# A change to a kernel

A Trainium2 kernel in raw Bass for eight cores. Each change is traced through the code before it is run; then its result is given, and at the end why.

## The inputs

From the reference program:

~~~python
D_MODEL = 1024
BATCH = 4
SEQ = 8192
DEPTH = 1
N_META = 16
GLA_HEADS = 4
GLA_DK = D_MODEL // 2
GLA_DV = D_MODEL
GLA_DKH = GLA_DK // GLA_HEADS
GLA_DVH = GLA_DV // GLA_HEADS
GLA_RANK = 16
GATE_TAU = 16.0
CHUNK = 64
META_PAD = CHUNK - N_META
CONF_CH = D_MODEL
CONF_K = 31
D_FF = 2816
FFN_K = 3
IN_WIDTHS = (GLA_DK, GLA_DK, GLA_DV, GLA_DV, GLA_RANK, 2 * CONF_CH, D_MODEL, D_MODEL)
N_IN = sum(IN_WIDTHS)
RMS_EPS = 1e-6
LN_EPS = 1e-5
def setup_inputs(seed: int = 0) -> dict:
    key = jax.random.key(seed)
    ks = jax.random.split(key, 24)
    nrm = lambda k, shape, s: jax.random.normal(k, shape, jnp.float32) * s
    return {
        "x": nrm(ks[0], (BATCH, SEQ, D_MODEL), 1.0),
        "meta_tokens": nrm(ks[1], (N_META, D_MODEL), 1.0),
        "norm_mix_g": 1.0 + nrm(ks[2], (DEPTH, D_MODEL), 0.02),
        "w_in": nrm(ks[3], (DEPTH, D_MODEL, N_IN), D_MODEL ** -0.5),
        "w_alpha_up": nrm(ks[4], (DEPTH, GLA_RANK, GLA_DK), GLA_RANK ** -0.5),
        "b_alpha": nrm(ks[5], (DEPTH, GLA_DK), 0.1),
        "gla_norm_g": 1.0 + nrm(ks[6], (DEPTH, GLA_DV), 0.02),
        "w_gla_o": nrm(ks[7], (DEPTH, GLA_DV, D_MODEL), GLA_DV ** -0.5),
        "conf_dw_w": nrm(ks[8], (DEPTH, CONF_K, CONF_CH), CONF_K ** -0.5),
        "conf_dw_b": nrm(ks[9], (DEPTH, CONF_CH), 0.02),
        "conf_ln_g": 1.0 + nrm(ks[10], (DEPTH, CONF_CH), 0.02),
        "conf_ln_b": nrm(ks[11], (DEPTH, CONF_CH), 0.02),
        "w_conf_o": nrm(ks[12], (DEPTH, CONF_CH, D_MODEL), CONF_CH ** -0.5),
        "w_out": nrm(ks[13], (DEPTH, D_MODEL, D_MODEL), D_MODEL ** -0.5),
        "norm_ffn_g": 1.0 + nrm(ks[14], (DEPTH, D_MODEL), 0.02),
        "w_up": nrm(ks[15], (DEPTH, D_MODEL, 2 * D_FF), D_MODEL ** -0.5),
        "ffn_dw_w": nrm(ks[16], (DEPTH, FFN_K, D_FF), FFN_K ** -0.5),
        "ffn_dw_b": nrm(ks[17], (DEPTH, D_FF), 0.02),
        "w_down": nrm(ks[18], (DEPTH, D_FF, D_MODEL), D_FF ** -0.5),
        "final_norm_g": 1.0 + nrm(ks[19], (D_MODEL,), 0.02),
    }
~~~

## The kernel

This version passes the check below. Parts that the changes do not touch are left out, as marked.

~~~python
import numpy as np
from contextlib import ExitStack
import concourse.bass as bass
import concourse.mybir as mybir
from concourse.bass_utils import run_bass_kernel_spmd
F32 = mybir.dt.float32
BF16 = mybir.dt.bfloat16
AF = mybir.ActivationFunctionType
ALU = mybir.AluOpType
D = 1024
NB = 3
TTM = NB * 128
# ... lines 13 to 17 left out
NR = 3 * NFQ
MR = NR // 2
# ... lines 20 to 23 left out
NPSUM = 8
PB = 4
PT = PB * 128
R_FG, R_G1, R_GG, R_CB, R_LG, R_LB, R_G2, R_CW, R_BA, R_FF = 0, 1, 2, 3, 4, 5, 6, 7, 38, 39
NROW = 64
# ... lines 29 to 32 left out
class Banks:
# ... lines 34 to 38 left out
    def take(self, *name, hold=False):
        while self.nxt in self.held:
            self.nxt = (self.nxt + 1) % NPSUM
        b = self.nxt
        self.nxt = (b + 1) % NPSUM
        if hold:
            self.held.add(b)
        u = Bank(b, self.count[b])
        self.count[b] += 1
        self.at[name] = u
        return u
    def free(self, u):
        self.held.discard(u.b)
def build_program(npre_blocks, nfull_blocks):
    nc = bass.Bass("TRN2", target_bir_lowering=False)
    dt = lambda name, shape, dtype, kind: nc.dram_tensor(name, shape, dtype, kind=kind).ap()
    xp = dt("xp", [max(npre_blocks, 1) * 128, D], F32, "ExternalInput")
# ... lines 56 to 71 left out
    ti_d = dt("conv_ti", [MR + 2, 256], F32, "ExternalInput")
    tw_d = dt("conv_tw", [NROW, NR], F32, "ExternalInput")
    identf_d = dt("identf", [128, 128], F32, "ExternalInput")
    mask_d = dt("cmask", [128, 128], F32, "ExternalInput")
# ... lines 76 to 124 left out
    assert npre_blocks % PB == 0 and nfull_blocks % NB == 0
    NPT = npre_blocks // PB
# ... lines 127 to 133 left out
    with ExitStack() as stack:
        sb = lambda name, shape, dtype: stack.enter_context(nc.sbuf_tensor(name, shape, dtype))
        sem = lambda name: stack.enter_context(nc.semaphore(name))
# ... lines 137 to 141 left out
        colv = sb("colv", [128, 8, NROW], F32)
# ... lines 143 to 148 left out
        Ti = sb("Ti", [MR + 2, 2, 128], BF16)
        WT = sb("WT", [MR, 2, D], F32)
# ... lines 151 to 155 left out
        with ExitStack() as pre:
            psbuf = lambda name, shape, dtype: pre.enter_context(nc.sbuf_tensor(name, shape, dtype))
            px = [psbuf(f"px{i}", [128, PB, D], F32) for i in range(2)]
            pxn = [psbuf(f"pxn{i}", [128, PB, D], BF16) for i in range(4)]
            pF = psbuf("pF", [128, 8, PT], BF16)
# ... lines 161 to 163 left out
            pkt = psbuf("pkt", [128, 4, PT], BF16)
            pkT = psbuf("pkT", [128, PB, 512], BF16)
            pae = psbuf("pae", [128, 4, PT], F32)
            pcum = psbuf("pcum", [128, 4, PT], F32)
            palr = psbuf("palr", [16, PT], BF16)
            pone = psbuf("pone", [128, PT], F32)
            pnb = psbuf("pnb", [128, 2, 4], F32)
            identf = psbuf("identf_s", [128, 128], F32)
            maskt = psbuf("maskt", [128, 128], F32)
            Tw = psbuf("Tw", [NROW, NR], F32)
# ... lines 174 to 176 left out
        Mb = pxn[NPT % 4]
# ... lines 178 to 188 left out
        Yb = [sb(f"Yb{i}", [MR + 2, 2, D], BF16) for i in range(2)]
# ... lines 190 to 206 left out
        psb = [stack.enter_context(nc.psum_tensor(f"ps{i}", [128, 512], F32)) for i in range(NPSUM)]
        filled = [sem(f"filled{i}") for i in range(NPSUM)]
        drained = [sem(f"drained{i}") for i in range(NPSUM)]
        piece_in = [sem(f"piece_in{i}") for i in range(NSLOT)]
        half_read = sem("half_read")
        cast_done = [sem(f"cast_done{i}") for i in range(ncast)]
        wau_in = sem("wau_in")
        cst_in = sem("cst_in")
        mask_in = sem("mask_in")
        fg_in = sem("fg_in")
        rows_zero = sem("rows_zero")
        identb_done = sem("identb_done")
        misc_done = sem("misc_done")
        mask4_done = sem("mask4_done")
        ones_done = sem("ones_done")
# ... lines 222 to 227 stand in the diff
        pscan_done = sem("pscan_done")
        pnb_done = sem("pnb_done")
        pw_done = sem("pw_done")
        Sbf0_done = sem("Sbf0_done")
        negb_done = sem("negb_done")
        trow_in = sem("trow_in")
        tab_in = sem("tab_in")
        blo_done = sem("blo_done")
        bias_kept = sem("bias_kept")
        bias_in = sem("bias_in")
        c0_done = sem("c0_done")
        x_in = [sem(f"x_in{i}") for i in range(2)]
        y_out = [sem(f"y_out{i}") for i in range(2)]
        x_sw = [sem(f"x_sw{i}") for i in range(2)]
# ... lines 242 to 273 left out
        U = P.at
# ... lines 275 to 282 left out
            return kt[:, m - 20, :]
        def cv(c, r_):
            return colv[:, c, r_:r_ + 1]
        def ffv(m, v_):
            s_, c = divmod(m, 8)
            return cv(c, R_FF + v_ * 3 + s_)
        vecs = hb[1]
        vrows = [(r_, 1, D, vin[nm][:, :]) for r_, nm in
                 [(R_G1, "norm_mix_g"), (R_GG, "gla_norm_g"), (R_CB, "conf_dw_b"), (R_LG, "conf_ln_g"),
                  (R_LB, "conf_ln_b"), (R_G2, "norm_ffn_g")]]
        vrows.append((R_CW, CK, D, cdw[:, :]))
        vrows.append((R_BA, 1, 512, vin["b_alpha"][:, :]))
        for v_ in range(4):
            src = fdw[v_:v_ + 1, :] if v_ < 3 else vin["ffn_dw_b"][:, :]
# ... lines 297 to 303 stand in the diff
        def empty(*name):
            u = U[name]
            return drained[u.b], u.n + 1
        def S_new(blk, h):
            return (S_done, 2 * blk + h // 2 + 1) if h % 2 == 0 else empty('dS', blk, h // 2)
        def prefix_over():
            return full('S', 3)
        def tensor_program(pe):
            seq = {'i': 0}
            def piece(name):
                i = seq['i']
                assert order[i] == pid[name], (name, i)
                seq['i'] = i + 1
                _, k, j = pieces[pid[name]]
                pe.wait_ge(piece_in[i % NSLOT], 16 * (i // NSLOT + 1))
                return wsl[i % NSLOT][:, 0:k * j].rearrange("p (k j) -> p k j", k=k)
            def take(*name, hold=False):
                u = P.take(*name, hold=hold)
                if u.n:
                    pe.wait_ge(drained[u.b], u.n)
                return u
            def wait_drained(*name):
                u = U[name]
                pe.wait_ge(drained[u.b], u.n + 1)
            def ws_matmul(u, wp, jc, src, TT):
                for k in range(8):
                    ins = pe.matmul(psb[u.b][:, 0:TT], wp[:, k, jc * 128:(jc + 1) * 128], src[:, k, 0:TT],
                                    start=(k == 0), stop=(k == 7))
                ins.then_inc(filled[u.b], 1)
            def ws_piece_done(u):
                piece_free.append((filled[u.b], u.n + 1))
            halves = {'n': 0}
            def as_group(tag, g, names, srcf, nb, nks):
                us = [take(*tag, b, hold=True) for b in range(nb)]
                kbase = 0
                for pi, nm in enumerate(names):
# ... lines 340 to 342 left out
                    for b in range(nb):
                        for kk in range(nk):
                            kc = kbase + kk
                            src = srcf(kc, b)
                            ins = pe.matmul(psb[us[b].b][:, 0:512], src[:, b * 128:(b + 1) * 128], wp[:, kk, :],
                                            start=(kc == 0), stop=(last and kk == nk - 1))
                        if last:
                            ins.then_inc(filled[us[b].b], 1)
                    if last:
                        piece_free.append((filled[us[-1].b], us[-1].n + 1))
# ... lines 353 to 359 left out
            def transposes(tag, g, nb, ready, rows=xn):
                pe.wait_ge(*ready)
                for cp in range(4):
                    u = take(tag, g, cp)
# ... lines 364 to 368 left out
                    ins.then_inc(filled[u.b], 1)
            def alpha_proj(g, TT):
                wp = piece('alr')
                u = take('alr', g)
# ... lines 373 to 377 left out
                ins.then_inc(filled[u.b], 1)
                ws_piece_done(u)
                wait_drained('alr', g)
                for h in range(4):
                    u = take('z', g, h)
                    pe.matmul(psb[u.b][:, 0:TT], wau[:, h * 128:(h + 1) * 128], alr_sb[:, 0:TT],
                              start=True, stop=True).then_inc(filled[u.b], 1)
            def k_proj(g, TT):
                for i in range(2):
                    wp = piece(('k', i))
                    for jc in range(2):
                        u = take('k', g, 2 * i + jc)
# ... lines 390 to 394 left out
            def kT_block(g, b):
                blk = NB * g + b
                u = take('kT', blk)
# ... lines 398 to 400 left out
                        wait_drained('k', g, h)
                for h in range(4):
                    ins = pe.transpose(pst[:, h * 128:(h + 1) * 128], kt[:, h, b * 128:(b + 1) * 128], identb[:, :])
                ins.then_inc(filled[u.b], 1)
            def state_block(g, b):
                blk = NB * g + b
                for hp in range(2):
                    u = take('dS', blk, hp)
                    if hp == 0:
                        wait_drained('kT', blk)
                        wait_drained('v', g, 0, b)
                        wait_drained('v', g, 1, b)
                    for hh in range(2):
                        h = 2 * hp + hh
                        ins = pe.matmul(psb[u.b][:, hh * 256:(hh + 1) * 256], kTs[:, b, h * 128:(h + 1) * 128],
                                        vt[:, b, h * 256:(h + 1) * 256], start=True, stop=True)
                    ins.then_inc(filled[u.b], 1)
            pe.wait_ge(cst_in, CST)
            for c in range(8):
# ... lines 420 to 431 stand in the diff
                else:
                    for h in range(4):
                        for n_ in range(2):
                            wait_drained('pM', NPT - 1, h, n_)
                for cp in range(4):
                    u = take('ptr', i, cp)
                    pst = psb[u.b][:, :].bitcast(BF16)
                    for c in (2 * cp, 2 * cp + 1):
                        for b in range(PB):
                            o_ = (c % 2) * PT + b * 128
                            ins = pe.transpose(pst[:, o_:o_ + 128], pxn[i % 4][:, b, c * 128:(c + 1) * 128], identb[:, :])
                    ins.then_inc(filled[u.b], 1)
            def p_alr(i):
                u = take('palr', i)
# ... lines 446 to 451 left out
                ins.then_inc(filled[u.b], 1)
            def p_z(i):
# ... lines 454 to 456 left out
                for h in range(4):
                    u = take('pz', i, h)
                    pe.matmul(psb[u.b][:, :], wau[:, h * 128:(h + 1) * 128], palr[:, :],
                              start=True, stop=True).then_inc(filled[u.b], 1)
            def p_k(i):
                for h in range(4):
                    u = take('pk', i, h)
# ... lines 464 to 466 left out
                    ins.then_inc(filled[u.b], 1)
            def p_kT(i):
                for h in range(4):
                    wait_drained('pk', i, h)
                for b in range(PB):
                    u = take('pkT', i, b)
# ... lines 473 to 475 left out
                    ins.then_inc(filled[u.b], 1)
            def p_M(i, half):
                if half == 0:
                    for b in range(PB):
                        wait_drained('pkT', i, b)
                for h in (2 * half, 2 * half + 1):
                    for n_ in range(2):
                        u = take('pM', i, h, n_)
                        for b in range(PB):
                            ins = pe.matmul(psb[u.b][:, :], pkT[:, b, h * 128:(h + 1) * 128],
                                            pxn[i % 4][:, b, n_ * 512:(n_ + 1) * 512], start=(b == 0), stop=(b == PB - 1))
                        ins.then_inc(filled[u.b], 1)
            def p_state():
                for gg in range(2):
                    us = [take('S', 2 * gg + hh, hold=True) for hh in range(2)]
                    if gg == 0:
                        for cp in range(4):
                            wait_drained('ptr', NPT, cp)
                    for kh in range(2):
                        wp = piece(('v', gg, kh))
                        for hh in range(2):
                            h = 2 * gg + hh
                            for kk in range(4):
                                kc = 4 * kh + kk
                                ins = pe.matmul(psb[us[hh].b][:, 0:256], pF[:, kc, h * 128:(h + 1) * 128],
                                                wp[:, kk, hh * 256:(hh + 1) * 256], start=(kc == 0), stop=(kc == 7))
                            if kh == 1:
                                ins.then_inc(filled[us[hh].b], 1)
                        if kh == 0:
                            ins.then_inc(half_read, 1)
                            halves['n'] += 1
                            piece_free.append((half_read, halves['n']))
                        else:
                            piece_free.append((filled[us[1].b], us[1].n + 1))
                    for u in us:
                        P.free(u)
            p_transposes(0)
# ... lines 513 to 519 stand in the diff
                    p_transposes(i + 1)
                    p_alr(i + 1)
                p_kT(i)
                p_M(i, 0)
            p_M(NPT - 1, 1)
            def head_transposes(ti):
                transposes('tru', ti, NB, (xn_done, 2 * NB * ti + NB))
            for ti in range(NFULL):
                g = ti
                TT = TTM
                if ti == 0:
                    head_transposes(0)
                    p_transposes(NPT)
                    p_state()
                    alpha_proj(0, TT)
                k_proj(g, TT)
                for i in range(2):
                    wp = piece(('q', i))
                    for jc in range(2):
                        u = take('q', g, 2 * i + jc)
# ... lines 540 to 546 left out
                def gates(nm, pieces_of):
                    for i in pieces_of:
                        wp = piece((nm, i))
                        for jc in range(2):
                            u = take(nm, g, 2 * i + jc)
                            ws_matmul(u, wp, jc, Fm[0], TT)
                        ws_piece_done(u)
                def gla_scores(b):
                    sl = slice(b * 128, (b + 1) * 128)
                    u = take('sc', g, b)
# ... lines 557 to 563 left out
                    ins.then_inc(filled[u.b], 1)
                def gla_out(b):
                    sl = slice(b * 128, (b + 1) * 128)
                    blk = NB * g + b
                    us = [take('o', blk, 0, hold=True), take('o', blk, 1, hold=True)]
# ... lines 569 to 572 left out
                    for h in range(4):
# ... lines 574 to 578 left out
                        if h % 2 == 1:
                            ins.then_inc(filled[u.b], 1)
# ... lines 581 to 583 left out
                def conv_to(b):
# ... lines 585 to 588 left out
                    for m in range(2):
                        for n_ in range(2):
                            u = take('cf', blk, m, n_)
# ... lines 592 to 594 left out
                            rows = slice(m * MR, (m + 1) * MR)
                            pe.matmul(psb[u.b][0:MR, :], Td[:, 0, rows], cb[:, blk % 4, cols], start=True, stop=False)
                            pe.matmul(psb[u.b][0:MR, :], Td[:, 1, rows], cb[:, (blk + 3) % 4, cols], start=False,
                                      stop=True).then_inc(filled[u.b], 1)
                def conv_from(b):
# ... lines 600 to 602 left out
                    for n_ in range(2):
                        u = take('cy', blk, n_)
# ... lines 605 to 608 left out
                        pe.matmul(psb[u.b][:, :], Ti[0:MR, 1, :], Yb[blk % 2][0:MR, 1, cols], start=False,
                                  stop=True).then_inc(filled[u.b], 1)
# ... lines 611 to 636 left out
                transposes('ctr', g, NB, (drained[u.b], u.n + 1), xc)
                for i in range(4):
                    wp = piece(('go', i))
                    for jc in range(2):
                        u = take('go', g, 2 * i + jc)
# ... lines 642 to 646 left out
                for i in range(4):
                    wp = piece(('co', i))
                    for jc in range(2):
                        u = take('co', g, 2 * i + jc)
# ... lines 651 to 662 left out
                for i in range(11):
# ... lines 664 to 668 left out
                    for jc in range(2):
                        u = take('ua', g, 2 * i + jc, hold=True)
# ... lines 671 to 674 left out
                    for jc in range(2):
                        u = take('ub', g, 2 * i + jc)
# ... lines 677 to 690 left out
        def scalar_program(act):
# ... lines 692 to 709 left out
            def evict_transposes(tag, g, nb, grow, dst):
                n_ = nb * 128
                for cp in (0, 2):
                    u = U[tag, g, cp]
                    pst = psb[u.b][:, :].bitcast(BF16)
                    act.activation(out=dst[:, 2 * cp, 0:n_], in_=pst[:, 0:n_], func=AF.Copy,
                                   scale=cv(2 * cp, grow))._wait_ge(*full(tag, g, cp))
                    act.activation(out=dst[:, 2 * cp + 1, 0:n_], in_=pst[:, TTM:TTM + n_], func=AF.Copy,
                                   scale=cv(2 * cp + 1, grow)).then_inc(drained[u.b], 1)
            def alpha(g, TT, nb, every):
                u = U['alr', g]
                act.activation(out=alr_sb[:, 0:TT], in_=psb[u.b][0:16, 0:TT],
                               func=AF.Copy)._wait_ge(*full('alr', g)).then_inc(drained[u.b], 1)
                for h in range(4):
# ... lines 724 to 726 left out
                    act.activation(out=a_e[:, h % 3, 0:TT], in_=psb[u.b][:, 0:TT], func=AF.Exp, scale=-1.0,
                                   bias=negb[:, h:h + 1])._wait_ge(*full('z', g, h)).then_inc(drained[u.b], 1)
# ... lines 729 to 731 left out
                        act.activation(out=ebt[:, h, 0:TT], in_=a_B[:, h % 2, 0:TT], func=AF.Exp,
                                       scale=-1.0 / 16)._wait_ge(scan_done, 4 * g + h + 1).then_inc(eb_done, 1)
                    else:
                        for b in range(nb):
                            c_ = b * 128 + 127
                            ins = act.activation(out=ebt[:, h, c_:c_ + 1], in_=a_B[:, h % 2, c_:c_ + 1],
                                                 func=AF.Exp, scale=-1.0 / 16)
                            if b == 0:
                                ins._wait_ge(scan_done, 4 * g + h + 1)
                        ins.then_inc(eb_done, 1)
                    act.activation(out=enbt[:, h, 0:TT], in_=a_B[:, h % 2, 0:TT], func=AF.Exp,
                                   scale=1.0 / 16).then_inc(enb_done, 1)
            def kT_evict(g, b):
                blk = NB * g + b
# ... lines 746 to 760 stand in the diff
                    n['ss'] += 1
            def p_rstd(i):
                if i >= 2:
                    act.wait_ge(pxn_done, PB * (i - 1))
                rstd_chain(PB, D, RMS_EPS, 4 * (i % 2))
            def p_softplus(i):
                for h in range(4):
                    u = U['pz', i, h]
                    if i:
                        act.wait_ge(*empty('pk', i - 1, h))
                    act.activation(out=pae[:, h, :], in_=psb[u.b][:, :], func=AF.Exp, scale=-1.0,
                                   bias=negb[:, h:h + 1])._wait_ge(*full('pz', i, h)).then_inc(drained[u.b], 1)
                    act.activation(out=pae[:, h, :], in_=pae[:, h, :], func=AF.Ln,
                                   bias=1.0)._wait_ge(*empty('pz', i, h)).then_inc(psp_ln, 1)
# ... lines 775 to 778 left out
            def p_evict_transposes(i):
                for cp in (0, 2):
                    u = U['ptr', i, cp]
                    pst = psb[u.b][:, :].bitcast(BF16)
                    act.activation(out=pF[:, 2 * cp, :], in_=pst[:, 0:PT], func=AF.Copy,
                                   scale=cv(2 * cp, R_G1))._wait_ge(*full('ptr', i, cp))
                    act.activation(out=pF[:, 2 * cp + 1, :], in_=pst[:, PT:2 * PT], func=AF.Copy,
                                   scale=cv(2 * cp + 1, R_G1)).then_inc(drained[u.b], 1)
            def p_evict_alr(i):
                u = U['palr', i]
                act.activation(out=palr[:, :], in_=psb[u.b][0:16, :],
                               func=AF.Copy)._wait_ge(*full('palr', i)).then_inc(drained[u.b], 1)
            def p_evict_kT(i):
                for b in range(PB):
                    u = U['pkT', i, b]
                    act.activation(out=pkT[:, b, :], in_=psb[u.b][:, :].bitcast(BF16)[:, 0:512],
                                   func=AF.Copy)._wait_ge(*full('pkT', i, b)).then_inc(drained[u.b], 1)
            def head_norm(ti):
                g = ti
                H = hb[g % 2]
                def ready(b):
                    if b == 0 and ti:
                        act.wait_ge(*full('tru2', g - 1, 3))
                    return (x_in[g % 2], 16) if g < 2 else (x_sw[g % 2], 16 * (g // 2))
                squares(H, lambda b: xn[:, b, :], NB, ready)
                rstd_chain(NB, D, RMS_EPS)
                scale_rows(H, NB)
            for i in range(2):
# ... lines 807 to 812 stand in the diff
                p_softplus(i)
                p_weights(i)
                if i + 2 < NPT:
                    p_squares(i + 2, (0, 1))
                if i + 1 < NPT:
                    p_evict_transposes(i + 1)
                    p_evict_alr(i + 1)
                p_evict_kT(i)
                if i + 2 < NPT:
                    p_squares(i + 2, (2, 3))
                    p_rstd(i + 2)
            head_norm(0)
            evict_transposes('tru', 0, NB, R_G1, Fm[0])
            p_evict_transposes(NPT)
            for h in range(4):
                u = U['S', h]
                act.activation(out=Sbf[:, h, :], in_=psb[u.b][:, 0:256],
                               func=AF.Copy)._wait_ge(*full('S', h)).then_inc(Sbf0_done, 1)
            for ti in range(NFULL):
# ... lines 832 to 836 left out
                for gg in range(2):
                    for b in range(NB):
                        u = U['v', g, gg, b]
                        act.activation(out=vt[:, b, gg * 512:(gg + 1) * 512], in_=psb[u.b][:, 0:512],
                                       func=AF.Copy)._wait_ge(*full('v', g, gg, b)).then_inc(drained[u.b], 1)
                def r_evict(gg):
                    for b in range(NB):
                        u = U['r', g, gg, b]
                        act.activation(out=rs[:, b, gg * 512:(gg + 1) * 512], in_=psb[u.b][:, 0:512],
                                       func=AF.Silu)._wait_ge(*full('r', g, gg, b)).then_inc(drained[u.b], 1)
                def c2_evict(gg):
                    for b in range(NB):
                        u = U['c2', g, gg, b]
                        act.activation(out=sigc[:, gg, b, :], in_=psb[u.b][:, 0:512],
                                       func=AF.Sigmoid)._wait_ge(*full('c2', g, gg, b)).then_inc(drained[u.b], 1)
                def gla_norm(b):
                    blk = NB * g + b
                    for h in range(4):
                        if h % 2 == 0:
                            act.wait_ge(*full('o', blk, h // 2))
# ... lines 857 to 878 left out
                def gate_evict(nm, sg, cs):
                    for c in cs:
                        u = U[nm, g, c]
                        act.activation(out=sg[:, c, 0:TT], in_=psb[u.b][:, 0:TT],
                                       func=AF.Sigmoid)._wait_ge(*full(nm, g, c)).then_inc(drained[u.b], 1)
# ... lines 884 to 906 left out
                for cp in range(4):
                    u = U['ctr', g, cp]
                    pst = psb[u.b][:, :].bitcast(BF16)
                    for cc in range(2):
# ... lines 911 to 913 left out
                        if cc == 0:
                            ins._wait_ge(*full('ctr', g, cp))
                        else:
                            ins.then_inc(drained[u.b], 1)
# ... lines 918 to 934 left out
                def ff_tap2(m):
                    if NFC * ti + m >= 3:
                        act.wait_ge(silu_done, NFC * ti + m - 2)
                    act.activation(out=a_e[:, m % 3, 0:TT], in_=psb[U['ua', g, m].b][:, 2:2 + TT], func=AF.Identity,
                                   scale=ffv(m, 2), bias=ffv(m, 3))._wait_ge(*full('ua', g, m)).then_inc(tap2_done, 1)
# ... lines 940 to 950 left out
                    act.wait_ge(u2_tail, ti + 1)
                if ti + 1 < NFULL:
                    evict_transposes('tru', g + 1, NB, R_G1, Fm[0])
                    alpha(g + 1, TT, NB, True)
                squares(H, lambda b: rs[:, b, :], NB, lambda b: empty('dn', g, 1, b))
                rstd_chain(NB, D, RMS_EPS)
        def vector_program(dve):
            n = {'rstd': 0}
            dve.memset(vecs[0:NROW, 0, :], 0.0).then_inc(rows_zero, 1)
            dve.memset(pone[:, :], 1.0)
            dve.memset(pnb[:, :, :], 0.0)
            dve.memset(elast[:, :], 1.0)
            dve.memset(Fh[:, :, 0:2], 0.0).then_inc(zeros_done, 1)
            for c in range(8):
# ... lines 965 to 975 stand in the diff
            dve.wait_ge(zeros_done, 1)
            def evict_transposes(tag, g, nb, grow, dst):
                n_ = nb * 128
                for cp in (1, 3):
                    u = U[tag, g, cp]
                    pst = psb[u.b][:, :].bitcast(BF16)
                    dve.tensor_scalar(dst[:, 2 * cp, 0:n_], pst[:, 0:n_], cv(2 * cp, grow), None,
                                      ALU.mult)._wait_ge(*full(tag, g, cp))
                    dve.tensor_scalar(dst[:, 2 * cp + 1, 0:n_], pst[:, TTM:TTM + n_], cv(2 * cp + 1, grow), None,
                                      ALU.mult).then_inc(drained[u.b], 1)
            def scans(g, TT):
                for h in range(4):
                    if 4 * g + h >= 2:
                        dve.wait_ge(enb_done, 4 * g + h - 1)
                    dve.tensor_tensor_scan(a_B[:, h % 2, 0:TT], rmask[:, 0:TT], a_e[:, h % 3, 0:TT], 0.0,
                                           ALU.mult, ALU.add)._wait_ge(sp_ln, 4 * g + h + 1).then_inc(scan_done, 1)
            def k_evict(g, TT):
                for h in range(4):
                    u = U['k', g, h]
                    dve.wait_ge(enb_done, 4 * g + h + 1)
                    dve.tensor_tensor(kt[:, h, 0:TT], psb[u.b][:, 0:TT], enbt[:, h, 0:TT],
                                      ALU.mult)._wait_ge(*full('k', g, h)).then_inc(drained[u.b], 1)
            def state_block(g, b):
                blk = NB * g + b
                for hp in range(2):
                    u = U['dS', blk, hp]
                    for hh in range(2):
# ... lines 1003 to 1008 left out
                        if hh == 0:
                            ins._wait_ge(*full('dS', blk, hp)).then_inc(S_done, 1)
                        else:
                            ins.then_inc(drained[u.b], 1)
            def p_scans(i):
# ... lines 1014 to 1020 left out
                dve.scalar_tensor_tensor(pnb[:, i % 2, :], pcum[:, :, PT - 1], -1.0 / 16, pnb[:, (i + 1) % 2, :],
                                         ALU.mult, ALU.add)._wait_ge(pscan_done, 4 * i + 4).then_inc(pnb_done, 1)
            def p_gather(i, half):
                for h in (2 * half, 2 * half + 1):
                    for n_ in range(2):
# ... lines 1026 to 1031 left out
                        else:
                            to = M32 if i < NPT - 1 else Mb
                            ins = dve.tensor_tensor(to[:, h, cols], psb[u.b][:, :], M32[:, h, cols], ALU.add)
                        ins._wait_ge(*full('pM', i, h, n_)).then_inc(drained[u.b], 1)
            def p_decayed_k(i):
                for h in range(4):
                    u = U['pk', i, h]
                    dve.wait_ge(pw_done, 4 * i + h + 1)
                    dve.tensor_tensor(pkt[:, h, :], psb[u.b][:, :], pae[:, h, :],
                                      ALU.mult)._wait_ge(*full('pk', i, h)).then_inc(drained[u.b], 1)
            def p_evict_transposes(i):
                for cp in (1, 3):
                    u = U['ptr', i, cp]
                    pst = psb[u.b][:, :].bitcast(BF16)
                    dve.tensor_scalar(pF[:, 2 * cp, :], pst[:, 0:PT], cv(2 * cp, R_G1), None,
                                      ALU.mult)._wait_ge(*full('ptr', i, cp))
                    dve.tensor_scalar(pF[:, 2 * cp + 1, :], pst[:, PT:2 * PT], cv(2 * cp + 1, R_G1), None,
                                      ALU.mult).then_inc(drained[u.b], 1)
            p_evict_transposes(0)
            dve.wait_ge(mask_in, 16)
            for h in range(4):
                dve.tensor_copy(mask4[:, h * 128:(h + 1) * 128], maskt[:, :]).then_inc(mask4_done, 1)
            for i in range(NPT):
# ... lines 1055 to 1060 stand in the diff
                p_gather(i, 0)
            p_gather(NPT - 1, 1)
            evict_transposes('tru', 0, NB, R_G1, Fm[0])
            p_evict_transposes(NPT)
            for h in range(4):
                u = U['S', h]
                dve.wait_ge(Sbf0_done, h + 1)
                dve.tensor_copy(S32[:, h, :], psb[u.b][:, 0:256]).then_inc(drained[u.b], 1)
            dve.memset(cb[:, 3, :], 0.0).then_inc(c0_done, 1)
            dve.memset(rmask[:, :], 1.0).then_inc(misc_done, 1)
            dve.wait_ge(misc_done, 1)
            for b in range(NB):
                dve.memset(rmask[:, b * 128:b * 128 + 1], 0.0).then_inc(misc_done, 1)
            dve.wait_ge(misc_done, 1 + NB)
            for ti in range(NFULL):
# ... lines 1076 to 1078 left out
                base = NPT + 1 + ti * 3
# ... lines 1080 to 1082 left out
                for h in range(4):
                    u = U['q', g, h]
                    dve.wait_ge(eb_done, 4 * g + h + 1)
                    dve.scalar_tensor_tensor(qt[:, h, 0:TT], psb[u.b][:, 0:TT], 128.0 ** -0.5, ebt[:, h, 0:TT],
                                             ALU.mult, ALU.mult)._wait_ge(*full('q', g, h)).then_inc(drained[u.b], 1)
                def masked(b):
                    u = U['sc', g, b]
                    dve.tensor_tensor(sTs[:, b, :], psb[u.b][:, 0:512], mask4[:, :],
                                      ALU.mult)._wait_ge(*full('sc', g, b)).then_inc(drained[u.b], 1)
# ... lines 1092 to 1097 left out
                def gla_gate(b):
                    blk = NB * g + b
                    for hp in range(2):
# ... lines 1101 to 1103 left out
                        dve.tensor_tensor(orr[:, b, cols], psb[u.b][:, :], rs[:, b, cols], ALU.mult)._wait_ge(
                            gsq_done, 4 * blk + 2 * hp + 2).then_inc(drained[u.b], 1)
                def gated(gg):
                    for b in range(NB):
                        u = U['c1', g, gg, b]
                        dve.wait_ge(*empty('c2', g, gg, b))
                        dve.tensor_tensor(cb[:, (NB * g + b) % 4, gg * 512:(gg + 1) * 512], psb[u.b][:, 0:512],
                                          sigc[:, gg, b, :], ALU.mult)._wait_ge(*full('c1', g, gg, b)).then_inc(
                                              drained[u.b], 1)
                def product(b):
                    blk = NB * g + b
                    if blk >= 2:
                        dve.wait_ge(*full('cy', blk - 2, 1))
                    elif b == 0:
                        dve.wait_ge(bias_in, 32)
                    for m in range(2):
                        for n_ in range(2):
                            u = U['cf', blk, m, n_]
                            cols = slice(n_ * 512, (n_ + 1) * 512)
                            dve.tensor_tensor(Yb[blk % 2][0:MR, m, cols], psb[u.b][0:MR, :], WT[:, m, cols],
                                              ALU.mult)._wait_ge(*full('cf', blk, m, n_)).then_inc(drained[u.b], 1)
                def moments(b):
                    blk = NB * g + b
                    for n_ in range(2):
                        dve.bn_stats(bns[:, b, n_, :], psb[U['cy', blk, n_].b][:, :])._wait_ge(
                            *full('cy', blk, n_)).then_inc(bns_done, 1)
                    dve.bn_aggr(mv[:, b, :], bns[:, b, :, :].rearrange("p a c -> p (a c)"))._wait_ge(
                        bns_done, 2 * blk + 2).then_inc(mv_done, 1)
                def normed(b):
                    blk = NB * g + b
                    for n_ in range(2):
                        u = U['cy', blk, n_]
                        dve.tensor_scalar(xc[:, b, n_ * 512:(n_ + 1) * 512], psb[u.b][:, :], mv[:, b, 0:1],
                                          lnr[:, b:b + 1], ALU.subtract, ALU.mult)._wait_ge(
                                              lnr_done, blk + 1).then_inc(drained[u.b], 1)
# ... lines 1139 to 1156 left out
                for m in range(8):
                    u = U['go', g, m]
                    dve.tensor_tensor(sg1[:, m, 0:TT], psb[u.b][:, 0:TT], sg1[:, m, 0:TT],
                                      ALU.mult)._wait_ge(*full('go', g, m)).then_inc(drained[u.b], 1)
                for m in range(8):
# ... lines 1162 to 1164 left out
                    dve.tensor_tensor(mtmp[:, m % 2, 0:TT], psb[u.b][:, 0:TT], sg2[:, m, 0:TT],
                                      ALU.mult)._wait_ge(*full('co', g, m)).then_inc(drained[u.b], 1)
                for gg in range(2):
                    for b in range(NB):
                        u = U['wo', g, gg, b]
                        dve.tensor_tensor(H[:, b, gg * 512:(gg + 1) * 512], psb[u.b][:, 0:512],
                                          H[:, b, gg * 512:(gg + 1) * 512],
                                          ALU.add)._wait_ge(*full('wo', g, gg, b)).then_inc(drained[u.b], 1)
# ... lines 1173 to 1177 left out
                def ff_taps(m):
# ... lines 1179 to 1183 left out
                    dve.scalar_tensor_tensor(A_, psb[ua.b][:, 0:TT], ffv(m, 0), A_, ALU.mult,
                                             ALU.add)._wait_ge(ff_done, n_ + 1).then_inc(drained[ua.b], 1)
                def ff_gate(m):
                    ub = U['ub', g, m]
                    dve.wait_ge(*full('ub', g, m))
                    dve.tensor_tensor(actT(m)[:, 0:TT], psb[ub.b][:, 0:TT], a_B[:, m % 2, 0:TT],
                                      ALU.mult)._wait_ge(silu_done, NFC * ti + m + 1).then_inc(drained[ub.b], 1)
# ... lines 1191 to 1198 left out
                for gg in range(2):
                    for b in range(NB):
                        u = U['dn', g, gg, b]
                        dve.tensor_tensor(H[:, b, gg * 512:(gg + 1) * 512], psb[u.b][:, 0:512],
                                          H[:, b, gg * 512:(gg + 1) * 512],
                                          ALU.add)._wait_ge(*full('dn', g, gg, b)).then_inc(drained[u.b], 1)
# ... lines 1205 to 1212 left out
        def gpsimd_program(pool):
            pool.dma_start(out=wau[:, :], in_=w_au[:, :]).then_inc(wau_in, 16)
            pool.dma_start(out=Td[:, :, :], in_=tf_d.rearrange("p (a r) -> p a r", a=2)).then_inc(tab_in, 16)
            pool.dma_start(out=Ti[:, :, :], in_=ti_d.rearrange("p (a r) -> p a r", a=2)).then_inc(tab_in, 16)
            def cast(gi):
                for p_i, (src, k, j) in enumerate(pieces):
                    if cast_group[p_i] == gi:
                        pool.dma_start(out=wsc[p_i][:, 0:k * j].rearrange("p (k j) -> p k j", k=k),
                                       in_=src).then_inc(cast_done[gi], 16)
            def p_scale(i):
                for b in range(PB):
                    c_ = 4 * (i % 2) + b
                    ins = pool.tensor_scalar(pxn[i % 4][:, b, :], px[i % 2][:, b, :], st_r[:, c_:c_ + 1], 0.0, ALU.mult,
                                             ALU.add)
                    if b == 0:
# ... lines 1228 to 1235 stand in the diff
            p_scale(1)
            for i in range(NPT):
                if i + 2 < NPT:
                    p_scale(i + 2)
                cast(i + 3)
            for gi in range(NPT + 3, ncast):
                cast(gi)
            pool.wait_ge(*prefix_over())
            for ti in range(NFULL):
                g = ti
                TT = TTM
                pool.wait_ge(grstd_done, ti + 1)
                for h in range(4):
                    ins = pool.tensor_scalar(xn[:, 2, h * 256:(h + 1) * 256], orr[:, 2, h * 256:(h + 1) * 256],
# ... lines 1250 to 1256 left out
                pool.tensor_scalar(xn[:, 2, :], hb[g % 2][:, 2, :], st_r[:, 2:3], 0.0, ALU.mult, ALU.add)._wait_ge(
                    rstd_done, NPT + 1 + ti * 3 + 1).then_inc(xn_done, 1)
                pool.tensor_copy(Fh[:, :, 0:2], Fh[:, :, TT:TT + 2])._wait_ge(
                    *full('ua', g, NFC - 1)).then_inc(u2_tail, 1)
# ... lines 1261 to 1267 left out
        def sync_program(sp):
            st = {'i': 0}
            def stream(upto):
                while st['i'] < min(upto, len(order)):
                    i = st['i']
                    p = order[i]
                    n_ = pieces[p][1] * pieces[p][2]
                    if i < 5 + NP:
                        sp.wait_ge(cast_done[cast_group[p]], cast_total[cast_group[p]])
                    if i >= NSLOT:
                        s_, v_ = piece_free[i - NSLOT]
                        sp.wait_ge(s_, v_)
                    sp.dma_start(out=wsl[i % NSLOT][:, 0:n_], in_=wsc[p][:, 0:n_]).then_inc(piece_in[i % NSLOT], 16)
                    st['i'] = i + 1
            def load(g):
                sp.dma_start(out=hb[g % 2][:, :, :],
                             in_=xf[g * TTM:(g + 1) * TTM, :].rearrange("(b p) d -> p b d", p=128)).then_inc(x_in[g % 2], 16)
            def p_load(i):
                r_ = (NPT - 1 - i) * PT
                if i >= 2:
# ... lines 1288 to 1302 stand in the diff
            sp.wait_ge(cast_done[0], cast_total[0])
            sp.dma_start(out=pwa[:, :, :], in_=wsc[0][:, 0:128].rearrange("p (k j) -> p k j", k=8)).then_inc(pw_in, 16)
            for i in range(2):
                sp.dma_start(out=pwk[:, i, :, :],
                             in_=wsc[1 + i].rearrange("p (k j) -> p k j", k=8)).then_inc(pw_in, 16)
            sp.dma_start(out=fgb[:, :], in_=vin["final_norm_g"].partition_broadcast(128)).then_inc(fg_in, 16)
            for i in range(2, NPT):
                p_load(i)
            load(0)
            u = U['wt', 1, 1]
            sp.wait_ge(filled[u.b], u.n + 1)
            load(1)
            stream(4)
            sp.wait_ge(*prefix_over())
            sp.wait_ge(bias_kept, 32)
            for i in range(2):
                sp.dma_start(out=Yb[i][MR:MR + 2, 0, :], in_=cbias[:, :]).then_inc(bias_in, 16)
            stream(len(order))
            sp.wait_ge(y_out[0], 16 * ((NFULL + 1) // 2))
            sp.wait_ge(y_out[1], 16 * (NFULL // 2))
# ... lines 1323 to 1342 left out
def conv_tables():
# ... lines 1344 to 1352 left out
    inv = np.concatenate([gr + gi, gi, -gr], axis=0).reshape(2, MR, 128)
    ti = np.zeros((MR + 2, 2, 128))
    ti[:MR] = inv.transpose(1, 0, 2)
    ti[MR:, 0] = 1.0
    p, q = np.cos(np.outer(HALO - np.arange(CK), th)), -np.sin(np.outer(HALO - np.arange(CK), th))
    tw = np.zeros((NROW, NR))
    tw[R_CW:R_CW + CK] = np.concatenate([p, q - p, p + q], axis=1)
    as_f32 = lambda a, n: np.ascontiguousarray(a.reshape(n, -1).astype(np.float32))
    return {"conv_tf": as_f32(tf, 128), "conv_ti": as_f32(ti, MR + 2), "conv_tw": as_f32(tw, NROW)}
def make_core_inputs(inputs, npre, nfull, cores=None):
    x = np.asarray(inputs["x"], dtype=np.float32)
    B, S, _ = x.shape
    meta = np.asarray(inputs["meta_tokens"], dtype=np.float32)
    sq = lambda k: np.ascontiguousarray(np.asarray(inputs[k], dtype=np.float32)[0])
    common = {
# ... lines 1368 to 1370 left out
        "identf": np.eye(128, dtype=np.float32),
# ... lines 1372 to 1379 left out
    for b in range(B):
# ... lines 1381 to 1383 left out
        ma["xp"] = np.zeros((max(npre, 1) * 128, D), np.float32)
# ... lines 1385 to 1387 left out
        mb["xp"] = np.ascontiguousarray(seq[0:max(npre, 1) * 128])
# ... lines 1389 to 1393 left out
    B, S, _ = x.shape
# ... lines 1395 to 1407 left out
~~~

## The check

Each version is built for the chip and then run in the instruction-level simulator with its race detector on. The run must end, and the outputs must be finite and agree with the reference within bounds. A version can fail by a data race, a semaphore race, a deadlock, NaN or inf, wrong values, a read of memory that it has not written, or a refusal by the build. The simulator fills memory that was never written with NaN and refuses most reads of bytes that still belong to an earlier tile.

## Change 1, to the kernel above

~~~diff
--- before.py
+++ after.py
@@ -222,6 +222,8 @@
         zeros_done = sem("zeros_done")
         pw_in = sem("pw_in")
         px_in = [sem(f"px_in{i}") for i in range(2)]
+        p0_in = [sem(f"p0_in{i}") for i in range(PB)]
+        id_in = sem("id_in")
         pxn_done = sem("pxn_done")
         psp_exp = sem("psp_exp")
         psp_ln = sem("psp_ln")
@@ -297,7 +299,7 @@
             for s_ in range(3):
                 n_ = 1024 if s_ < 2 else DFF - 2048
                 vrows.append((R_FF + v_ * 3 + s_, 1, n_, src[:, s_ * 1024:s_ * 1024 + n_]))
-        CST = 16 * (2 + len(vrows))
+        CST = 16 * (1 + len(vrows))
         def full(*name):
             u = U[name]
             return filled[u.b], u.n + 1
@@ -420,12 +422,14 @@
                 u = take('vec', c)
                 pe.transpose(psb[u.b][:, 0:NROW], vecs[0:NROW, 0, c * 128:(c + 1) * 128],
                              identf[0:NROW, 0:NROW]).then_inc(filled[u.b], 1)
-            for m in range(2):
-                for n_ in range(2):
-                    u = take('wt', m, n_)
-                    pe.matmul(psb[u.b][0:MR, :], Tw[:, m * MR:(m + 1) * MR], vecs[0:NROW, 0, n_ * 512:(n_ + 1) * 512],
-                              start=True, stop=True).then_inc(filled[u.b], 1)
             pe.wait_ge(identb_done, 1)
+            def conv_weights():
+                for m in range(2):
+                    for n_ in range(2):
+                        u = take('wt', m, n_)
+                        pe.matmul(psb[u.b][0:MR, :], Tw[:, m * MR:(m + 1) * MR],
+                                  vecs[0:NROW, 0, n_ * 512:(n_ + 1) * 512],
+                                  start=True, stop=True).then_inc(filled[u.b], 1)
             def p_transposes(i):
                 if i < NPT:
                     pe.wait_ge(pxn_done, PB * (i + 1))
@@ -513,7 +517,9 @@
             p_alr(0)
             for i in range(NPT):
                 p_z(i)
-                if i:
+                if i == 0:
+                    conv_weights()
+                else:
                     p_M(i - 1, 1)
                 p_k(i)
                 if i + 1 < NPT:
@@ -746,15 +752,21 @@
                 u = U['kT', blk]
                 act.activation(out=kTs[:, b, :], in_=psb[u.b][:, :].bitcast(BF16)[:, 0:512],
                                func=AF.Copy)._wait_ge(*full('kT', blk)).then_inc(drained[u.b], 1)
-            act.wait_ge(cst_in, CST)
+            act.wait_ge(rows_zero, 1)
+            for r_, nr, n_, src in vrows:
+                act.dma_start(out=vecs[r_:r_ + nr, 0, 0:n_], in_=src).then_inc(cst_in, 16)
+            act.dma_start(out=Tw[:, :], in_=tw_d[:, :]).then_inc(cst_in, 16)
+            act.wait_ge(id_in, 16)
             act.activation(out=identb[:, :], in_=identf[:, :], func=AF.Copy).then_inc(identb_done, 1)
-            act.wait_ge(negb_done, 1)
             def p_squares(i, bs):
                 for b in bs:
                     if b == 0:
                         if i >= 4:
                             act.wait_ge(*full('pM', i - 4, 3, 1))
-                        act.wait_ge(px_in[i % 2], 16 * (i // 2 + 1))
+                        if i:
+                            act.wait_ge(px_in[i % 2], 16 * (i // 2 + i % 2))
+                    if i == 0:
+                        act.wait_ge(p0_in[b], 16)
                     c_ = 4 * (i % 2) + b
                     act.activation(out=pxn[i % 4][:, b, :], in_=px[i % 2][:, b, :], func=AF.Square,
                                    accum_out=st_ss[:, c_:c_ + 1]).then_inc(ss_done, 1)
@@ -807,6 +819,7 @@
                 p_squares(i, range(PB))
                 p_rstd(i)
             act.wait_ge(bias_kept, 32)
+            act.wait_ge(negb_done, 1)
             p_evict_transposes(0)
             p_evict_alr(0)
             for i in range(NPT):
@@ -965,11 +978,6 @@
                 u = U['vec', c]
                 dve.tensor_copy(colv[:, c, :], psb[u.b][:, 0:NROW])._wait_ge(*full('vec', c)).then_inc(drained[u.b], 1)
                 dve.wait_ge(drained[u.b], u.n + 1)
-            for m in range(2):
-                for n_ in range(2):
-                    u = U['wt', m, n_]
-                    dve.tensor_copy(WT[:, m, n_ * 512:(n_ + 1) * 512],
-                                    psb[u.b][0:MR, :])._wait_ge(*full('wt', m, n_)).then_inc(drained[u.b], 1)
             dve.tensor_copy(bhi, brow)._wait_ge(trow_in, 16).then_inc(blo_done, 1)
             dve.tensor_tensor(blo, brow, bhi, ALU.subtract)._wait_ge(blo_done, 1).then_inc(blo_done, 1)
             dve.tensor_scalar(negb[:, :], colv[:, 0:4, R_BA], -1.0, None, ALU.mult).then_inc(negb_done, 1)
@@ -1055,6 +1063,12 @@
                 p_scans(i)
                 if i:
                     p_gather(i - 1, 1)
+                else:
+                    for m in range(2):
+                        for n_ in range(2):
+                            u = U['wt', m, n_]
+                            dve.tensor_copy(WT[:, m, n_ * 512:(n_ + 1) * 512],
+                                            psb[u.b][0:MR, :])._wait_ge(*full('wt', m, n_)).then_inc(drained[u.b], 1)
                 p_decayed_k(i)
                 if i + 1 < NPT:
                     p_evict_transposes(i + 1)
@@ -1228,8 +1242,7 @@
                         ins._wait_ge(rstd_done, i + 1)
                     ins.then_inc(pxn_done, 1)
             cast(0)
-            pool.wait_ge(identb_done, 1)
-            pool.wait_ge(negb_done, 1)
+            pool.wait_ge(px_in[1], 16)
             cast(1)
             p_scale(0)
             cast(2)
@@ -1288,15 +1301,14 @@
                     sp.wait_ge(pxn_done, PB * (i - 1))
                 sp.dma_start(out=px[i % 2][:, :, :],
                              in_=xp[r_:r_ + PT, :].rearrange("(b p) d -> p b d", p=128)).then_inc(px_in[i % 2], 16)
-            p_load(0)
-            sp.dma_start(out=identf[:, :], in_=identf_d[:, :]).then_inc(cst_in, 16)
-            sp.wait_ge(rows_zero, 1)
-            for r_, nr, n_, src in vrows:
-                sp.dma_start(out=vecs[r_:r_ + nr, 0, 0:n_], in_=src).then_inc(cst_in, 16)
-            sp.dma_start(out=maskt[:, :], in_=mask_d[:, :]).then_inc(mask_in, 16)
-            sp.dma_start(out=Tw[:, :], in_=tw_d[:, :]).then_inc(cst_in, 16)
+            for b in range(PB):
+                r_ = (NPT - 1) * PT + b * 128
+                sp.dma_start(out=px[0][:, b, :], in_=xp[r_:r_ + 128, :]).then_inc(p0_in[b], 16)
+                if b == 0:
+                    sp.dma_start(out=identf[:, :], in_=identf_d[:, :]).then_inc(id_in, 16)
             sp.dma_start(out=brow, in_=vin["conf_dw_b"][:, :]).then_inc(trow_in, 16)
             p_load(1)
+            sp.dma_start(out=maskt[:, :], in_=mask_d[:, :]).then_inc(mask_in, 16)
             sp.wait_ge(blo_done, 2)
             sp.dma_start(out=cbias[0:1, :], in_=bhi).then_inc(bias_kept, 16)
             sp.dma_start(out=cbias[1:2, :], in_=blo).then_inc(bias_kept, 16)
~~~

### Trace

1. The hunks in order.
- Semaphores: `p0_in[0..3]` and `id_in` are added.
- `CST` drops from `16 * (2 + len(vrows))` to `16 * (1 + len(vrows))`.
- PE: the four `wt` matmuls move into `conv_weights()`, defined after `pe.wait_ge(identb_done, 1)`.
- PE loop: `conv_weights()` runs at i == 0, between `p_z(0)` and `p_k(0)`.
- ACT: now issues the `vrows` loads into `vecs` and the `Tw` load on `cst_in`. It waits `id_in` 16, not `cst_in`, before the `identb` copy; the `negb_done` wait is dropped there; `p_squares` waits on `p0_in[b]` for i == 0.
- ACT: `negb_done` is waited before `p_evict_transposes(0)`.
- DVE: the four `WT` copies move from before `bhi` to after `p_scans(0)`.
- Pool: the waits on `identb_done` and `negb_done` become one on `px_in[1]`.
- SP: `p_load(0)` becomes four block loads on `p0_in`; `identf` signals `id_in`; `maskt` moves after `p_load(1)`; the `rows_zero` wait and the `vecs` and `Tw` loads leave.

2. `cst_in` count. The old incrementers were `identf`, `len(vrows)` row loads and `Tw`, which is 2 + len(vrows) DMAs. The new ones are the row loads and `Tw`, 1 + len(vrows). The constant matches, so PE's `pe.wait_ge(cst_in, CST)` is met when every row and `Tw` have landed. One thing left that count: `identf`.

3. Who waits for `identf` now? The writer is `sp.dma_start(out=identf[:, :], in_=identf_d[:, :]).then_inc(id_in, 16)`. The readers are ACT's `identb` copy, behind `act.wait_ge(id_in, 16)`, and PE's `pe.transpose(psb[u.b][:, 0:NROW], vecs[0:NROW, 0, c * 128:(c + 1) * 128], identf[0:NROW, 0:NROW])` for c = 0..7.

On PE the order is `pe.wait_ge(cst_in, CST)`, `for c in range(8):`, `take('vec', c)`, then the transpose. The `take` calls are PE's first, so for eight banks from a fresh counter `u.n` is 0 and no `drained` wait is emitted. `pe.wait_ge(identb_done, 1)` is the wait that would carry `id_in` to PE, through ACT. It stands after the loop, so it covers `p_transposes` and everything later, but not these eight reads. No wait on `id_in` appears in the printed PE program.

4. Can `cst_in` reaching `CST` imply that `identf` landed? The DMAs that raise it are issued by ACT before `act.wait_ge(id_in, 16)`, and only after `act.wait_ge(rows_zero, 1)`. `rows_zero` comes from DVE's first memset, which depends on no DMA. So no increment of `cst_in` follows the `identf` load.

`identf` is on SP's queue, the row loads on ACT's. The Trainium skill's DMA page states that nothing orders DMAs across the 16 engines, that two DMAs on one queue are not ordered either, and that the ordering an author has is the completion semaphore. `identf` is issued early, second on SP, and would usually land well before more than a dozen row loads do. That is timing, not an order. The PE read of `identf[0:64, 0:64]` and the DMA write of it are therefore unordered accesses to the same SBUF bytes.

5. Other places: `vecs`. The memset of `vecs[0:NROW, 0, :]` raises `rows_zero`, and ACT waits for it before writing rows. The `wt` matmuls read `vecs` and `Tw` after `cst_in`. `load(1)` overwrites `hb[1]`, which is `vecs`; SP waits `filled` of `U['wt', 1, 1]`, which covers the last matmul in its new position, and PE matmuls complete in program order. Closed. The address of `brow` is not printed, so the effect of SP losing its `rows_zero` wait on it cannot be settled.

6. Counts for `px`. `px_in[0]` is now raised by loads 2, 4, and so on. The wait is `16 * (i // 2 + i % 2)`: i = 2 gives 16, i = 4 gives 32; for `px_in[1]`, i = 1 gives 16 and i = 3 gives 32. All equal the increments issued. For i = 0, each block b waits `p0_in[b]` 16 on its own semaphore. Pool's `p_scale(0)` reads `px[0]` after `rstd_done`, which ACT raises after all four squares. Pool's new `px_in[1]` wait at 16: the second increment, by `p_load(3)`, needs `pxn_done` at 8, which Pool itself raises later. No mixed increments there.

7. Does the moved `wt` work deadlock? PE issues z(0), then takes four `wt` banks, then pk(0). DVE runs `p_scans(0)`, drains `wt` 0..3, then `p_decayed_k(0)`. The scans need ACT's `p_softplus(0)`, which needs only the pz banks already filled, and at i == 0 has no `pk` wait. ACT's `negb_done` wait before `p_evict_transposes(0)` depends on DVE's `colv` copies, on `trow_in` and on `blo_done`; none depends on ACT beyond its issued row loads and `Tw` load. `bias_kept` needs `blo_done` 2 and SP, both met earlier. `id_in` is raised by SP with no prior wait. No cycle is found. `WT` is read first in `product` on the same engine, after many waits.

8. `negb` and `colv` on ACT. `colv` is read as `scale=cv(...)` first in `p_evict_transposes(0)`, after `negb_done`, which follows the `colv` copies on DVE, each waited through `drained`. `negb` is read in `p_softplus`, later. Both are covered. `maskt` is still guarded by `mask_in` 16 on DVE.

9. Weighing. The counts, banks and waits of the remaining hunks hold on the printed lines. The fault that stands is step 3: the eight `vec` transposes read `identf`, whose load left `cst_in` for `id_in`, and PE meets `identb_done` only after those reads. It is present on every schedule, since no chain of waits links them, and PE meets it first. If the load is early the values would be right, but the race detector is expected to report an unordered DMA write and PE read on `identf`. If the load were late the read would be of memory not yet written, but the race is the more certain finding. The forecast is a data race.

Verdict before the run: it fails with a data race (chance of passing: 5 in 100).

### Result

The version failed with a data race.

~~~text
RaceCondition: Single-core race (core 0)
READ(identf_s) without proper synchronization with prior op WRITE(identf_s) that updates id_in to 16, but this READ only waited on id_in >= 0. The prior op is SDMA packets on HWDGE queue of SP (qSPDynamicHW) engines 0,1,2,3,4,5,6,7,8,9,10,11,12,13,14,15 (#1 on engine 0).
Prior Instruction I-25656 :  SP DMACopy out=[dt.float32@identf_s_set:[[128, 128], [1, 128]]] in=[dt.float32@identf_set:[[128, 128], [1, 128]]] queue=qSPDynamicHW mode=Copy oob_is_err=True cce_op=AluOpType.bypass single_packet=False ant_dge_precooked=True  update:S[id_in]+=16
Current Instruction I-47 :  PE Matmult out=[dt.float32@ps0_set:[[512, 128], [1, 64]]] in=[dt.float32@identf_s_set:[[128, 64], [1, 64]], dt.float32@hb1_set:[[3072, 64], [1, 128]]] start_tensor_calc=True stop_tensor_calc=True is_transpose=True tile_size=(64, 128) tile_position=(0, 0)  update:S[filled0]++1
~~~

## Trying a fix

Step 3 found this fault. The prior op is SP's load of `identf_s`, raising `id_in` to 16; the current one, I-47, is PE's 64-row `vec` transpose into ps0. Its `id_in >= 0` means that no wait carried `id_in` to PE before `pe.wait_ge(identb_done, 1)`.

~~~diff
--- before.py
+++ after.py
@@ -419,4 +419,5 @@
                     ins.then_inc(filled[u.b], 1)
             pe.wait_ge(cst_in, CST)
+            pe.wait_ge(id_in, 16)
             for c in range(8):
                 u = take('vec', c)
~~~

PE now waits for the full count of the `identf` load before its first transpose, so all eight reads are ordered after the write. `id_in` has one incrementer, SP issues it with no wait in front, and PE and ACT both wait for 16, so no deadlock or semaphore race is added. No storage is used. The remaining risk is a second fault behind the first, chiefly around `brow`, whose address is not printed and whose load lost the `rows_zero` wait. Chance of passing: 87 in 100.

The patched version passed the check.

The run confirms that the added `pe.wait_ge(id_in, 16)` closes the race, and it reported no second fault; the patched version was not run on a chip. The patch cures the fault: PE now has the load's full count before its first `vec` transpose. It gives up only PE's freedom to start these transposes before `identf` lands, which the kernel before the change did not have either. The printed lines show no other place to mend.

## Why change 1 failed

The rule is the Trainium skill's DMA page: a DMA's data has landed only once its full completion count is reached, and nothing orders DMAs across the engines. Before the change the `identf` load was one of the 22 loads counted in `CST`, 352, and that count protected these transposes; the 21 loads left make 336. A chip could therefore transpose against bytes that have not arrived; how often was not measured.

The trace in hindsight. The forecast was right. Step 3 decided it: the wait on `identb_done` "stands after the loop, so it covers `p_transposes` and everything later, but not these eight reads". Step 4 closed the only other route, through `cst_in`. The counts recompute: 1 + 20 loads, `px_in` 16 and 32, `pxn_done` 8.

Step 5 left `brow`'s address open; step 6 rested on the unprinted `rstd_chain`, step 7 on the unprinted body of `p_scans`. The patched version adds only one wait on PE, so those places stand unchanged in it and the simulator found no fault there; neither version was run on a chip.

To carry over. When a load is moved from a shared counting semaphore to one of its own, list every reader of its buffer on every engine and check that each has a wait leading to the new semaphore before its first read, not after it.
